# A change to a kernel

A Trainium2 kernel in Tile for eight cores. Each change is traced through the code before it is run; then its result is given, and at the end why.

## The inputs

From the reference program:

~~~python
D_MODEL = 1024
BATCH = 1
SEQ = 512
DEPTH = 1
PLE_DIM = 256
RET_HEADS = 4
RET_QK_DIM = 128
RET_V_DIM = 256
RET_QK_WIDTH = RET_HEADS * RET_QK_DIM
RET_V_WIDTH = RET_HEADS * RET_V_DIM
RET_CHUNK = 128
ROPE_BASE = 10000.0
CONV_CH = D_MODEL
CONV_WIDTH = 31
N_EXPERTS = 32
TOP_K = 4
D_FF = D_MODEL
SWIGLU_LIMIT = 7.0
SWIGLU_ALPHA = 1.702
MOE_BLOCK = 128
EPS = 1e-6
IN_WIDTHS = (RET_QK_WIDTH, RET_QK_WIDTH, RET_V_WIDTH, RET_V_WIDTH, CONV_CH, CONV_CH, D_MODEL, D_MODEL)
IN_WIDTH = 2 * RET_QK_WIDTH + 2 * RET_V_WIDTH + 2 * CONV_CH + 2 * D_MODEL
kernel_name = "hybrid_retention_conformer_moe_block"
_drawn_inputs = setup_float32
def setup_float32(seed: int = 0) -> dict:
    key = jax.random.key(0)
    ks = jax.random.split(key, 24)
    f32 = jnp.float32
    L, D = DEPTH, D_MODEL
    def nrm(k, shape, fan_in):
        return jax.random.normal(k, shape, f32) * (fan_in ** -0.5)
    def gain(k, shape):
        return 1.0 + 0.02 * jax.random.normal(k, shape, f32)
    def small(k, shape):
        return 0.01 * jax.random.normal(k, shape, f32)
    return {
        "x": jax.random.normal(ks[0], (BATCH, SEQ, D), f32),
        "p": jax.random.normal(ks[1], (DEPTH, BATCH, SEQ, PLE_DIM), f32),
        "g_mix": gain(ks[2], (L, D)),
        "w_in": nrm(ks[3], (L, D, IN_WIDTH), D),
        "ret_gn_w": gain(ks[4], (L, RET_V_WIDTH)),
        "w_ret_out": nrm(ks[5], (L, RET_V_WIDTH, D), RET_V_WIDTH),
        "w_dw": nrm(ks[6], (L, CONV_WIDTH, CONV_CH), CONV_WIDTH),
        "b_dw": small(ks[7], (L, CONV_CH)),
        "conv_ln_w": gain(ks[8], (L, CONV_CH)),
        "conv_ln_b": small(ks[9], (L, CONV_CH)),
        "w_conv_out": nrm(ks[10], (L, CONV_CH, D), CONV_CH),
        "b_conv_out": small(ks[11], (L, D)),
        "w_o": nrm(ks[12], (L, D, D), D),
        "g_ffn": gain(ks[13], (L, D)),
        "w_router": nrm(ks[14], (L, D, N_EXPERTS), D),
        "b_router": small(ks[15], (L, N_EXPERTS)),
        "w_gu": nrm(ks[16], (L, N_EXPERTS, D, 2 * D_FF), D),
        "b_gu": small(ks[17], (L, N_EXPERTS, 2 * D_FF)),
        "w_down": nrm(ks[18], (L, N_EXPERTS, D_FF, D), D_FF),
        "b_down": small(ks[19], (L, N_EXPERTS, D)),
        "g_ple": gain(ks[20], (L, D)),
        "w_ple_gate": nrm(ks[21], (L, D, D), D),
        "w_ple_proj": nrm(ks[22], (L, PLE_DIM, D), PLE_DIM),
        "g_final": gain(ks[23], (D,)),
    }
def setup_float32(seed=0):
    import zlib
    import numpy as np
    out = dict(_drawn_inputs(seed))
    spreads = {}
    factors = {'ret_gn_w': 2.815,
     'conv_ln_b': 3.869,
     'b_gu': 8.0,
     'b_down': 8.0,
     'g_ple': 140.208,
     'g_final': 24.608,
     'b_dw': 3.156,
     'b_conv_out': 2.849}
    for name, (base, spread) in spreads.items():
        noise = np.random.default_rng([zlib.crc32(name.encode()), seed]).standard_normal(out[name].shape)
        drawn = base * np.exp(spread * noise) if base else spread * noise
        out[name] = __import__('jax').numpy.asarray(drawn.astype(out[name].dtype))
    for name, factor in factors.items():
        out[name] = (out[name] * factor).astype(out[name].dtype)
    return out
def setup_inputs():
    return {k: jnp.asarray(v).astype(jnp.bfloat16) for k, v in setup_float32(0).items()}
~~~

## The kernel

This version passes the check below. Parts that the changes do not touch are left out, as marked.

~~~python
import numpy as np
from concourse import mybir, bass
BF = mybir.dt.bfloat16
F16 = mybir.dt.float16
F32 = mybir.dt.float32
I32 = mybir.dt.int32
ALU = mybir.AluOpType
ACTF = mybir.ActivationFunctionType
GROUPS = [list(range(8))]
CAP = 112
NTAP = 23
EPS = 1e-6
def input_shard_spec():
    c = ("core_a", "core_b", "hbm")
    return {
        "w_gu": (None, c, None, None),
        "b_gu": (None, c, None),
        "w_down": (None, c, None, None),
        "p": (None, None, c, None),
        "ret_gn_w": (None, c),
        "conv_ln_w": (None, c),
        "conv_ln_b": (None, c),
# ... lines 23 to 29 left out
def _consts():
# ... lines 31 to 38 left out
    tri = (r[:, None] < r[None, :]).astype(np.float32)
    ones = np.ones((128, 128))
    iota = np.broadcast_to(r[None, :] + 1, (128, 128))
    cb = np.concatenate([ident, tri, ones, iota, cosf, sinf], 1).astype(np.float16)
    h = np.arange(4, dtype=np.float64)
    lg = np.log1p(-np.exp2(-5.0 - h))
# ... lines 45 to 47 left out
class _InOrder:
    def __init__(self, tc):
        self.tc, self.eng = tc, tc.nc.tensor
        self.last = self.bb = None
    def pin(self, i):
        self.tc.keep_in_program_order(i)
        bb = self.tc.nc.cur_bb
        if self.last is not None and self.bb is bb:
            self.tc.add_manual_dep(
                i.ins, self.last.ins.name,
                mybir.DependencyInfo(mybir.DependencyClass.NoSync, mybir.DependencyReason.DATA), reason="issue order")
        self.last, self.bb = i, bb
        return i
    def matmul(self, *a, **k):
        return self.pin(self.eng.matmul(*a, **k))
    def transpose(self, *a, **k):
        return self.pin(self.eng.transpose(*a, **k))
def kernel(tc, ins, outs):
# ... lines 66 to 73 left out
    from contextlib import ExitStack
    es, es2 = ExitStack(), ExitStack()
    with es:
        cp = es.enter_context(tc.sbuf_pool(name="cp", bufs=1))
        wp = es.enter_context(tc.sbuf_pool(name="wp", bufs=1))
        sp = es.enter_context(tc.sbuf_pool(name="sp", bufs=2))
        pp = es.enter_context(tc.psum_pool(name="pp", bufs=1))
        def mm_tile(name, shape=(128, 512), dtype=F32):
            return pp.tile(list(shape), dtype, name=name, tag="mm", bufs=4)
        def tp_tile(name, shape=(128, 512), dtype=F16):
            return pp.tile(list(shape), dtype, name=name, tag="tp", bufs=2)
        def ac_tile(name, shape=(128, 512), dtype=F32):
            return pp.tile(list(shape), dtype, name=name, tag="ac", bufs=2)
        def t1(name, shape=(128, 512), dtype=F16):
            return sp.tile(list(shape), dtype, name=name, tag="t1", bufs=8)
        def t2(name, shape=(128, 512), dtype=F32):
            return sp.tile(list(shape), dtype, name=name, tag="t2", bufs=4)
        def big(name, shape, dtype=BF):
            return wp.tile(list(shape), dtype, name=name, tag="big16", bufs=8)
        def after(i, j):
            tc.add_manual_dep(
                i.ins, j.ins.name,
                mybir.DependencyInfo(mybir.DependencyClass.NoSync, mybir.DependencyReason.DATA), reason="issue order")
        chain, hold = [], []
        def wdma(o, i):
            ins_ = nc.sync.dma_start(out=o, in_=i)
            if chain:
                after(ins_, chain[-1])
            if len(chain) >= 4:
                tc.add_manual_dep(
                    ins_.ins, chain[-4].ins.name,
                    mybir.DependencyInfo(mybir.DependencyClass.Sync, mybir.DependencyReason.DATA),
                    reason="bound the loads in flight")
            if hold:
                tc.add_manual_dep(
                    ins_.ins, hold.pop().ins.name,
                    mybir.DependencyInfo(mybir.DependencyClass.Sync, mybir.DependencyReason.DATA),
                    reason="behind an exchange")
            chain.append(ins_)
            if len(chain) > 8:
                small()
            return ins_
        zt = cp.tile([128, 128], BF, name="zt")
        nc.vector.memset(zt[:], 0.0)
        def warm_pe(n):
            t = tp_tile("warm", (128, 512), F32)
            for _ in range(n):
                pe.matmul(t[:].rearrange("p (a b) -> p a b", a=4), lhsT=zt[:],
                          rhs=zt[:].unsqueeze(1).to_broadcast([128, 4, 128]), start=True, stop=True)
        warm_pe(12)
        xx = big("xx", (128, 8192), F16)
        x_sb = xx[:, 0:4096].bitcast(BF).rearrange("p (a b) -> p a b", a=4)
        cosf, sinf, dec = xx[:, 4096:4608], xx[:, 4608:5120], xx[:, 5120:5632]
        cpad, qT, kT = xx[:, 5632:6174], xx[:, 6176:6688], xx[:, 6688:7200]
        v_sb = xx[:, 7200:7712].rearrange("p (a b) -> p a b", a=4)
        v1 = xx[0:40, 7712:7840].bitcast(BF)
        v2 = cp.tile([128, 128], BF, name="v2")
        bdwb = xx[:, 7968:8096].bitcast(BF)
        win = big("win", (128, 8, 8, 128))
        hd = big("hd", (128, 8192), F16)
        hT = hd[:, 0:4096].rearrange("p (a b) -> p a b", a=8)
        v3 = hd[0:4, 8064:8192].bitcast(BF)
        dg = hd[:, 4096:4096 + 31 * 128].rearrange("p (a b) -> p a b", a=31)
        cb = cp.tile([128, 3 * 128 + 128], F16, name="cb")
        ident, tri, ones = cb[:, 0:128], cb[:, 128:256], cb[:, 256:384]
        iota = cb[:, 384:384 + CAP]
        warm = cp.tile([128, 1], F32, name="warm")
        nc.vector.memset(warm[:], 0.0)
        nc.scalar.activation(out=warm[:], in_=warm[:], func=ACTF.Sigmoid)
        for k in range(2):
            nc.sync.dma_start(out=x_sb[:, k, :], in_=ins["x"][0, k * 128:(k + 1) * 128, :])
        nc.sync.dma_start(out=cb[:], in_=cb_d[:, 0:512])
        for k in range(2, 4):
            nc.sync.dma_start(out=x_sb[:, k, :], in_=ins["x"][0, k * 128:(k + 1) * 128, :])
        nc.scalar.dma_start(out=v1[0:8, :], in_=ins["g_mix"][0, :].rearrange("(a b) -> a b", b=128))
        nc.scalar.dma_start(out=v1[8:39, :], in_=ins["w_dw"][0, :, :])
        nc.scalar.dma_start(out=bdwb[0:1, :], in_=ins["b_dw"][0:1, :])
        hoff = (pid // 2) * 128
        offs = [4096 + pid * 128, 3072 + pid * 128, hoff, 512 + hoff, 1024 + pid * 128,
                2048 + pid * 128, 5120 + pid * 128, 6144 + pid * 128]
        for b in range(8):
            wdma(win[:, b, :, :],
                 ins["w_in"][0, :, bass.ds(offs[b], 128)].rearrange("(j p) c -> p j c", p=128))
            if b == 1:
                nc.sync.dma_start(out=xx[:, 4096:5120], in_=cb_d[:, 512:1536])
        smalls = [(dec, dec_d[bass.ds(pid // 2, 1), :, :].rearrange("a p c -> p (a c)"))]
        smalls += [(v3[i:i + 1, :], ins[nm][0:1, :])
                   for i, nm in enumerate(("ret_gn_w", "conv_ln_w", "conv_ln_b", "b_conv_out"))]
        smalls.append((v2[0:64, :], ins["b_gu"][0, :, :].rearrange("e (a b) -> (e a) b", b=128)))
        def small():
            if smalls:
                o, i = smalls.pop(0)
                nc.sync.dma_start(out=o, in_=i)
        wsm = cp.tile([128, 4096], BF, name="wsm", tag="wsm", bufs=1)
        wrc = []
        for q, nm in enumerate(("w_ret_out", "w_conv_out")):
            t = wsm[:, q * 1024:q * 1024 + 1024].rearrange("p (a b) -> p a b", a=8)
            wdma(t, ins[nm][0, :, :].rearrange("(j p) c -> p j c", p=128))
            wrc.append(t)
        wo = wsm[:, 2048:3072]
        wdma(wo, ins["w_o"][0, :, :])
        wgu, wdn = [], []
        def load_expert(e, first=0, stop=24):
            todo = []
            if first == 0:
                gs = [big(f"wgu{e}{hf}", (128, 2, 2, 8, 256)) for hf in range(2)]
                wgu.append(gs)
                wdn.append(big(f"wdn{e}", (128, 4, 8, 256)))
            for hf in range(2):
                for u in range(2):
                    for i in range(2):
                        c0 = u * 1024 + (hf * 2 + i) * 256
                        for jj in range(2):
                            todo.append((wgu[e][hf][:, u, i, jj * 4:jj * 4 + 4, :],
                                         ins["w_gu"][0, e, jj * 512:jj * 512 + 512, c0:c0 + 256]))
            for c in range(4):
                for jj in range(2):
                    todo.append((wdn[e][:, c, jj * 4:jj * 4 + 4, :],
                                 ins["w_down"][0, e, jj * 512:jj * 512 + 512, c * 256:c * 256 + 256]))
            for o, i in todo[first:stop]:
                wdma(o, i.rearrange("(j p) c -> p j c", p=128))
        s8 = lambda name, shape, dtype=F16: cp.tile(list(shape), dtype, name=name, tag="s8", bufs=4)
        xown = cp.tile([128, 512], BF, name="xown")
        gffn = cp.tile([128, 512], BF, name="gffn")
        gple = cp.tile([128, 512], BF, name="gple")
        gfin = cp.tile([128, 512], BF, name="gfin")
        wr = cp.tile([128, 8, 32], BF, name="wr")
        br = cp.tile([64, 32], BF, name="br")
        pairm = cp.tile([128, 128], F32, name="pairm")
        bdn = cp.tile([32, 1024], BF, name="bdn")
        pown = cp.tile([64, 256], BF, name="pown")
        late = []
        hq = lambda ap: ap.rearrange("p (h q c) -> p h q c", h=2, q=2)
        hc = lambda ap: ap.rearrange("p (h c) -> p h c", h=2)
        for q in range(2):
            sl = slice(q * 64, q * 64 + 64)
            smalls.append((hc(xown[sl, :]), hq(ins["x"][0, bass.ds(pid * 64, 64), :])[:, :, q, :]))
            for t_, g_ in ((gffn, ins["g_ffn"][0:1, :]), (gple, ins["g_ple"][0:1, :]),
                           (gfin, ins["g_final"][:].unsqueeze(0))):
                (smalls if t_ is gffn else late).append(
                    (hc(t_[sl, :]), hq(g_)[:, :, q, :].to_broadcast([64, 2, 256])))
        smalls.append((wr[:], ins["w_router"][0, :, :].rearrange("(j p) c -> p j c", p=128)))
        smalls.append((br[:], ins["b_router"][0:1, :].to_broadcast([64, 32])))
        for h in range(2):
            nc.vector.tensor_tensor(out=pairm[:, h * 64:h * 64 + 64], in0=ident[:, 0:64], in1=ident[:, 64:128],
                                    op=ALU.add)
        late.append((bdn[:], ins["b_down"][0, :, :]))
        late.append((pown[:], ins["p"][0, 0, :, :]))
        identb = cp.tile([128, 128], BF, name="identb")
        nc.vector.tensor_copy(identb[:], ident)
        nhalf = cp.tile([128, 1], F32, name="nhalf")
        nc.vector.memset(nhalf[:], -0.5)
        ss = cp.tile([128, 4], F32, name="ss")
        rs = cp.tile([128, 4], F32, name="rs")
        drs = t1("drs", (128, 4, 128))
        for k in range(4):
            if k % 2 == 0:
                jk = t2("junk_a", (128, 1024), F16)
                nc.scalar.activation(out=jk[:], in_=x_sb[:, k, :], func=ACTF.Square, accum_out=ss[:, k:k + 1])
            else:
                jk2 = t2("junk_v", (128, 1024), F16)
                nc.vector.scalar_tensor_tensor(out=jk2[:], in0=x_sb[:, k, :], scalar=1.0, in1=x_sb[:, k, :],
                                               op0=ALU.mult, op1=ALU.mult, accum_out=ss[:, k:k + 1])
            if k % 2 == 1:
                q = slice(k - 1, k + 1)
                nc.vector.tensor_scalar(out=rs[:, q], in0=ss[:, q], scalar1=1.0 / 1024, scalar2=EPS,
                                        op0=ALU.mult, op1=ALU.add)
                nc.gpsimd.tensor_tensor(out=rs[:, q], in0=rs[:, q], in1=nhalf[:].to_broadcast([128, 2]), op=ALU.pow)
                for kk in (k - 1, k):
                    nc.vector.tensor_scalar(out=drs[:, kk, :], in0=ident, scalar1=rs[:, kk:kk + 1],
# ... lines 244 to 246 left out
        vec = cp.tile([128, 40], F32, name="vec")
        nc.vector.tensor_copy(vec[:, 0:39], ps[:, 0:39])
        gm, wdw = vec[:, 0:8], vec[:, 8:39]
        for j in range(8):
            pt = mm_tile("ps_t")
            for k in range(4):
                pe.matmul(pt[:, k * 128:(k + 1) * 128], lhsT=x_sb[:, k, j * 128:(j + 1) * 128],
                                 rhs=drs[:, k, :], start=True, stop=True)
            if j % 2 == 0:
                last_v = nc.vector.tensor_scalar(out=hT[:, j, :], in0=pt[:], scalar1=gm[:, j:j + 1], scalar2=None,
                                        op0=ALU.mult)
            else:
                last_a = nc.scalar.activation(out=hT[:, j, :], in_=pt[:], func=ACTF.Copy, scale=gm[:, j:j + 1])
        load_expert(0)
        nc.vector.memset(cpad[:, 0:30], 0.0)
        for w in range(NTAP):
            if w % 3 == 2:
                i_ = nc.scalar.activation(out=dg[:, w, :], in_=ident, func=ACTF.Copy, scale=wdw[:, w:w + 1])
            else:
                i_ = nc.vector.tensor_scalar(out=dg[:, w, :], in0=ident, scalar1=wdw[:, w:w + 1], scalar2=None,
                                             op0=ALU.mult)
            after(i_, last_a if w % 3 == 2 else last_v)
        def proj(b):
            t = mm_tile(f"pj{b}")
            for j in range(8):
                pe.matmul(t[:], lhsT=win[:, b, j, :], rhs=hT[:, j, :], start=(j == 0), stop=(j == 7))
            return t
        def projT(b):
            t = mm_tile(f"pjT{b}", (128, 4, 128))
            for tt in range(4):
                for j in range(8):
                    pe.matmul(t[:, tt, :], lhsT=hT[:, j, tt * 128:(tt + 1) * 128], rhs=win[:, b, j, :],
                                     start=(j == 0), stop=(j == 7))
            return t
        def rot(t, o):
            raw = t1("rraw")
            nc.scalar.activation(out=raw[:], in_=t[:], func=ACTF.Copy)
            c_ = t1("rc")
            s_ = t1("rsn")
            nc.vector.tensor_tensor(out=c_[:], in0=raw[:], in1=cosf, op=ALU.mult)
            nc.vector.tensor_tensor(out=s_[0:64, :], in0=raw[64:128, :], in1=sinf[64:128, :], op=ALU.mult)
            nc.vector.tensor_tensor(out=s_[64:128, :], in0=raw[0:64, :], in1=sinf[0:64, :], op=ALU.mult)
            nc.vector.tensor_tensor(out=o, in0=c_[:], in1=s_[:], op=ALU.add)
        sgc = cp.tile([128, 8, 24], F32, name="sgc")
        sgo = cp.tile([128, 8, 24], F32, name="sgo")
        CA = s8("CA", (128, 8, 512))
        ZA = s8("ZA", (128, 8, 512))
        X1 = s8("X1", (128, 2, 8, 256))
        H2 = s8("H2", (128, 2, 8, 256))
        WG = cp.tile([128, 4, 32], F16, name="WG")
        MG = cp.tile([128, 4, 32], F16, name="MG")
        cc = es2.enter_context(tc.collective(
            replica_groups=GROUPS, shared_outs=[t[:] for t in (sgc, sgo, CA, ZA, X1, MG, H2, WG)], sems=10))
        free = list(cc.sems)
        def send(o, i, **kw):
            recv = free.pop(0)
            inc = cc.remote_dma_broadcast_einops(o, i, remote_sem=recv, **kw)
            cc.wait_inc(recv, inc, acquire=[o])
        mo_last = []
        def moments(sg, nm, behind=None):
            mv = cp.tile([128, 4, 2], F32, name="mv" + nm)
            for k in range(4):
                i_ = nc.vector.bn_aggr(out=mv[:, k, :], in_=sg[:, :, k * 6:k * 6 + 6])
                if behind is not None and k == 0:
                    after(i_, behind)
            rr = cp.tile([128, 4], F32, name="rr" + nm)
            mo_last.append(nc.vector.tensor_scalar(out=rr[:], in0=mv[:, :, 1], scalar1=EPS, scalar2=None, op0=ALU.add))
            nc.gpsimd.tensor_tensor(out=rr[:], in0=rr[:], in1=nhalf[:].to_broadcast([128, 4]), op=ALU.pow)
            return mv, rr
        pb = proj(0)
        sgb = t1("sgb")
        nc.scalar.activation(out=sgb[:], in_=pb[:], func=ACTF.Sigmoid)
        pa = proj(1)
        nc.vector.tensor_tensor(out=cpad[:, 30:542], in0=pa[:], in1=sgb[:], op=ALU.mult)
# ... lines 321 to 324 left out
        for w in range(NTAP, 31):
            tap = cpad[:, w:w + 512]
            if w == NTAP:
                nc.vector.tensor_scalar(out=cacc[:], in0=tap, scalar1=wdw[:, w:w + 1], scalar2=None, op0=ALU.mult)
            else:
                nc.vector.scalar_tensor_tensor(out=csum[:] if w == 30 else cacc[:], in0=tap, scalar=wdw[:, w:w + 1],
                                               in1=cacc[:], op0=ALU.mult, op1=ALU.add)
        pc = ac_tile("pc", (128, 4, 128))
        pe.matmul(pc[:], lhsT=ones[0:1, :], rhs=bdwb[0:1, :].unsqueeze(1).to_broadcast([1, 4, 128]),
                  start=True, stop=False)
        for k in range(4):
            for w in range(NTAP):
# ... lines 337 to 340 left out
        stc = cp.tile([128, 4, 6], F32, name="stc")
# ... lines 342 to 346 left out
        pv = projT(4)
        nc.scalar.activation(out=v_sb, in_=pv[:], func=ACTF.Copy)
        ps = tp_tile("ps_v3", (128, 4), BF)
        pe.transpose(ps[:], v3, identb[0:4, 0:4])
        vec3 = cp.tile([128, 4], F32, name="vec3")
# ... lines 352 to 354 left out
        for jt in range(4):
            n = 512 - 128 * jt
            t = mm_tile("psc") if jt < 2 else tp_tile("psc2", (128, 512), F32)
            pe.matmul(t[:, 0:n], lhsT=kT[:, jt * 128:(jt + 1) * 128], rhs=qT[:, jt * 128:512],
                             start=True, stop=True)
            s = t1(f"sc{jt}", (128, n))
            last_sc = nc.vector.tensor_tensor(out=s[:], in0=t[:, 0:n], in1=dec[:, 0:n], op=ALU.mult)
            sc.append(s)
        mvc, rrc = moments(sgc, "c", last_sc)
        cn = t1("cn", (128, 4, 128))
# ... lines 365 to 368 left out
        sgg = t1("sgg", (128, 4, 128))
        nc.scalar.activation(out=sgg[:], in_=pg[:], func=ACTF.Sigmoid)
        po = ac_tile("po", (128, 4, 128))
        for i in range(4):
            for jt in range(i + 1):
                pe.matmul(po[:, i, :], lhsT=sc[jt][:, (i - jt) * 128:(i - jt + 1) * 128], rhs=v_sb[:, jt, :],
                                 start=(jt == 0), stop=(jt == i))
        sto = cp.tile([128, 4, 6], F32, name="sto")
# ... lines 377 to 386 left out
        csg = t1("csg")
        nc.scalar.activation(out=csg[:], in_=pct[:], func=ACTF.Sigmoid, scale=lnw, bias=lnb)
        sm = []
        for b in (6, 7):
            pm = proj(b)
            t = t1(f"sm{b}")
            nc.scalar.activation(out=t[:], in_=pm[:], func=ACTF.Sigmoid)
            sm.append(t)
        warm_pe(6)
        sgp = cp.tile([128, 2, 24], F32, name="sgp")
        i_ = nc.vector.tensor_copy(sgp[:], sgo[:, bass.ds((vpid // 2) * 2, 2), :])
# ... lines 398 to 408 left out
        nc.vector.tensor_tensor(out=z[:], in0=z[:], in1=sgg[:], op=ALU.mult)
        pzt = tp_tile("ps_zt")
        for k in range(4):
            pe.transpose(pzt[:, k * 128:(k + 1) * 128], z[:, k, :], ident)
        zT = t1("zT")
        nc.vector.tensor_scalar(out=zT[:], in0=pzt[:], scalar1=gnw, scalar2=None, op0=ALU.mult)
        send(ZA[:], zT[:], repeat="R p f -> S p R f")
        load_expert(1)
        ps = tp_tile("ps_v2", (128, 64), BF)
        pe.transpose(ps[:], v2[0:64, :], identb[0:64, 0:64])
        bgu = cp.tile([128, 4, 16], F32, name="bgu")
        nc.vector.tensor_copy(bgu[:].rearrange("p a b -> p (a b)"), ps[:])
        bup1 = cp.tile([128, 4, 8], F32, name="bup1")
        nc.vector.tensor_scalar(out=bup1[:], in0=bgu[:, :, 8:16], scalar1=1.0, scalar2=None, op0=ALU.add)
        def rowmm(t, lhs, rhs, n):
            for j in range(n):
                for q in range(2):
                    pe.matmul(hc(t[q * 64:q * 64 + 64, :]), lhsT=lhs(j), rhs=hq(rhs(j))[:, :, q, :],
                              start=(j == 0), stop=(j == n - 1))
        def ymm(q, src):
            t = mm_tile(f"py{q}")
            for r in range(8):
                pe.matmul(t[:], lhsT=wrc[q][:, r, :], rhs=src[:, r, :], start=(r == 0), stop=(r == 7))
            return t
        warm_pe(8)
        yc = ymm(1, CA)
        mx2 = t1("mx2")
        nc.vector.scalar_tensor_tensor(out=mx2[:], in0=yc[:], scalar=bco, in1=sm[1][:], op0=ALU.add, op1=ALU.mult)
        warm_pe(15)
        yr = ymm(0, ZA)
        mx1 = t1("mx1", (128, 4, 8, 16))
        mix = t1("mix", (128, 4, 8, 16))
        tk = lambda t: t[:].rearrange("c (s k p) -> c k s p", s=8, k=4)
        for k in range(4):
            nc.vector.tensor_tensor(out=mx1[:, k, :, :], in0=tk(yr)[:, k, :, :], in1=tk(sm[0])[:, k, :, :],
                                    op=ALU.mult)
            nc.vector.tensor_tensor(out=mix[:, k, :, :], in0=mx1[:, k, :, :], in1=tk(mx2)[:, k, :, :], op=ALU.add)
        mixw = mix[:].rearrange("c k s p -> c k (s p)")
        PO = hd[:, 4096:8192].rearrange("p (h q k c) -> p h q k c", h=2, q=2, k=4)
        A2A = dict(rearrange="R (S p) j f -> S (j p) R f", sizes={"p": 16})
        for h in range(2):
            for k in range(4):
                t = mm_tile("pwo")
                pe.matmul(t[:], lhsT=mixw[:, k, :], rhs=wo[:, h * 512:h * 512 + 512], start=True, stop=True)
                i_ = t[:].rearrange("p (q c) -> p q c", q=2)
                if k % 2 == 1 and h * 4 + k != 7:
                    nc.vector.tensor_copy(PO[:, h, :, k, :], i_)
                else:
                    nc.scalar.activation(out=PO[:, h, :, k, :], in_=i_, func=ACTF.Copy)
            send(X1[:, h], PO[:, h].rearrange("p q k c -> p (q k) c"), **A2A)
        warm_pe(17)
        x1 = t2("x1")
        x1g = t1("x1g")
        jk1 = t1("junk_r")
        s1 = cp.tile([128, 2], F32, name="s1")
        for h in range(2):
# ... lines 465 to 468 left out
            nc.vector.tensor_tensor(out=x1[:, cs], in0=pw[:], in1=xown[:, cs], op=ALU.add)
            nc.scalar.activation(out=jk1[:, cs], in_=x1[:, cs], func=ACTF.Square, accum_out=s1[:, h:h + 1])
            nc.vector.tensor_tensor(out=x1g[:, cs], in0=x1[:, cs], in1=gffn[:, cs], op=ALU.mult)
        def rms_of(s, nm, up=1.0):
            t = tp_tile("ps_rms", (128, 1), F32)
            n = s.shape[1]
            for c in range(n):
                pe.matmul(t[:], lhsT=pairm[:], rhs=s[:, c:c + 1], start=(c == 0), stop=(c == n - 1))
            v = cp.tile([128, 1], F32, name=nm + "v")
            nc.vector.tensor_scalar(out=v[:], in0=t[:], scalar1=1.0 / 1024 / up ** 2, scalar2=EPS / up ** 2, op0=ALU.mult,
                                    op1=ALU.add)
            r = cp.tile([128, 1], F32, name=nm + "r")
            nc.gpsimd.tensor_tensor(out=r[:], in0=v[:], in1=nhalf[:], op=ALU.pow)
            return r
        warm_pe(3)
        r1 = rms_of(s1, "r1")
        x1n = t1("x1n")
# ... lines 486 to 488 left out
        def send_h2(h):
            send(H2[:, h], x1n[:, h * 256:h * 256 + 256], repeat="R (j p) f -> S (R p) j f", sizes={"p": 16})
        send_h2(0)
        def to_T(src, nm):
            pt = tp_tile("ps_xt", (128, 4, 128))
            for jj in range(4):
                pe.transpose(pt[:, jj, :], src[:, jj * 128:(jj + 1) * 128], ident)
            o = t1(nm, (128, 4, 128))
            nc.vector.tensor_copy(o[:], pt[:])
            return o
        def dch(jj, q):
            return jj // 2 * 4 + q * 2 + jj % 2
        x1T = to_T(x1g, "x1T")
        warm_pe(4)
        pl = tp_tile("ps_l", (64, 32), F32)
        for j in range(8):
            pe.matmul(pl[:], lhsT=x1T[:, j % 4, (j // 4) * 64:(j // 4) * 64 + 64], rhs=wr[:, dch(j % 4, j // 4), :],
                             start=(j == 0), stop=(j == 7))
        lg = cp.tile([64, 32], F32, name="lg")
        nc.vector.scalar_tensor_tensor(out=lg[:], in0=pl[:], scalar=r1[0:64, :], in1=br[:], op0=ALU.mult,
                                       op1=ALU.add)
        m8 = cp.tile([64, 8], F32, name="m8")
        nc.vector.max(out=m8[:], in_=lg[:])
        msk = cp.tile([64, 32], F16, name="msk")
# ... lines 513 to 515 left out
        for e in range(2, 4):
            load_expert(e)
        smalls.extend(late)
        wpg = big("wpg", (128, 8, 1024))
        wpp = big("wpp", (128, 2, 1024))
        wdma(wpp[:], ins["w_ple_proj"][0, :, :].rearrange("(j p) c -> p j c", p=128))
        while smalls:
            small()
        for jj in range(4):
            wdma(wpg[:, 2 * jj:2 * jj + 2, :],
                 ins["w_ple_gate"][0, jj * 256:(jj + 1) * 256, :].rearrange("(j p) c -> p j c", p=128))
        abank = [ac_tile(f"abank{i}", (128, 4, 128)) for i in range(2)]
        pbank = [mm_tile(f"pbank{i}", (128, 4, 128)) for i in range(4)]
        for t in abank + pbank:
            pe.matmul(t[:], lhsT=zt[:], rhs=zt[:].unsqueeze(1).to_broadcast([128, 4, 128]), start=True, stop=True)
        warm_pe(3)
        zc = cp.tile([64, 32], F32, name="zc")
        nc.vector.tensor_scalar(out=zc[:], in0=lg[:], scalar1=m8[:, 0:1], scalar2=None, op0=ALU.subtract)
        sa = cp.tile([64, 32], F32, name="sa")
        sb_ = cp.tile([64, 32], F32, name="sb_")
        nc.scalar.activation(out=sa[:], in_=zc[:], func=ACTF.Sigmoid)
        nc.scalar.activation(out=sb_[:], in_=zc[:], func=ACTF.Sigmoid, scale=-1.0)
        nc.vector.reciprocal(out=sb_[:], in_=sb_[:])
        nc.vector.tensor_tensor(out=sa[:], in0=sa[:], in1=sb_[:], op=ALU.mult)
        wsum = cp.tile([64, 1], F32, name="wsum")
# ... lines 541 to 543 left out
        W = cp.tile([64, 32], F16, name="W")
        nc.vector.tensor_scalar(out=W[:], in0=sa[:], scalar1=wsum[:], scalar2=None, op0=ALU.mult)
        send(WG[:], W[:], repeat="R (k p) f -> S (R p) k f", sizes={"p": 16})
        es2.close()
        M4 = cp.tile([128, 4, 4], F16, name="M4")
        nc.vector.tensor_copy(M4[:], MG[:, :, bass.ds(vpid * 4, 4)])
# ... lines 550 to 558 left out
        pos = cp.tile([128, 16], F32, name="pos")
        nc.vector.scalar_tensor_tensor(out=pos[:], in0=pp_[:, 0:16], scalar=1.0, in1=f2(M4), op0=ALU.add, op1=ALU.mult)
        cnt = cp.tile([1, 4], I32, name="cnt")
        nc.vector.tensor_scalar(out=cnt[:], in0=pp_[0:1, 16:20], scalar1=1.0, scalar2=float(CAP), op0=ALU.max,
                                op1=ALU.min)
        over = cp.tile([1, 2], I32, name="over")
        omax = cp.tile([1, 1], F32, name="omax")
        nc.vector.tensor_reduce(out=omax[:], in_=pp_[0:1, 16:20], axis=mybir.AxisListType.X, op=ALU.max)
        nc.vector.tensor_scalar(out=over[:, 0:1], in0=omax[:], scalar1=float(CAP), scalar2=None, op0=ALU.is_gt)
        W4 = cp.tile([128, 4, 4], F16, name="W4")
        nc.vector.tensor_copy(W4[:], WG[:, :, bass.ds(vpid * 4, 4)])
        shreg = [nc.tensor.shape_register(e) for e in range(4)]
        _, nrow = nc.values_load_multi_w_load_instructions(
            cnt[0:1, 0:4], engines=[mybir.EngineType.PE], min_val=1, max_val=CAP,
            skip_runtime_bounds_check_because="clamped to [1, CAP] where the counts are made")
        def load_count(e):
            nc.tensor.move_shape([shreg[e]], [[(1, nrow[e])]])
        GG = cp.tile([128, 4096], BF, name="GG", tag="wsm", bufs=1)
        G = GG[:, 0:2048].rearrange("p (a b c) -> p a b c", a=4, b=4)[:, :, :, 0:CAP]
        GT = GG[0:CAP, 2048:4096].bitcast(F16).rearrange("p (a b c) -> p a b c", a=4, b=4)
        wsl = cp.tile([CAP, 4], F32, name="wsl")
# ... lines 580 to 586 left out
        def flat(t):
            return t[:].rearrange("p a b -> p (a b)")
        def cw(e, ap):
            return ap.shape_from_register(shreg[e])
        def gather(e):
            load_count(e)
            xe = sp.tile([128, 8, CAP], BF, name="xe", tag="xa", bufs=4)
# ... lines 594 to 604 left out
        def slots():
            pw_ = tp_tile("ps_w", (CAP, 4), F32)
            for e in range(4):
                for k in range(4):
                    pe.matmul(pw_[:, e:e + 1], lhsT=G[:, e, k, :], rhs=W4[:, k, e:e + 1], start=(k == 0), stop=(k == 3))
            nc.vector.tensor_copy(wsl[:], pw_[:])
        def turn_g(e):
            pgt = tp_tile("ps_gt", (CAP, 4, 128), BF)
            for k in range(4):
                pe.transpose(pgt[:, k, :], G[:, e, k, :], identb)
            nc.scalar.activation(out=GT[:, e, :, :], in_=pgt[:], func=ACTF.Copy)
        acts = {}
        def gate_up(e, xe, fq, between=None):
            if fq == 0:
                acts[e] = sp.tile([128, 8, CAP], BF, name="act", tag="xa", bufs=4)
# ... lines 620 to 645 left out
        def down(e, act, h):
            t = abank[h]
            for d in range(4):
                for f in range(8):
                    pe.matmul(cw(e, t[:, d, 0:CAP]),
                                     lhsT=wdn[e][:, h * 2 + d // 2, f, (d % 2) * 128:(d % 2) * 128 + 128],
                                     rhs=cw(e, act[:, f, :]), start=(f == 0), stop=(f == 7))
            yT = sp.tile([128, 4, CAP], BF, name="yT", tag="yT", bufs=2)
            if h == 0:
                nc.vector.tensor_copy(yT[:], t[:, :, 0:CAP])
            else:
                nc.scalar.activation(out=yT[:], in_=t[:, :, 0:CAP], func=ACTF.Copy)
            return yT
        def turn(e, yT, h):
            p = tp_tile("pyt", (CAP, 4, 128), BF)
            for d in range(4):
                pe.transpose(p[:, d, :], yT[:, d, :], identb)
            if h == 0:
                nc.vector.tensor_scalar(out=yb[:, e, h, :], in0=p[:].rearrange("p a b -> p (a b)"),
                                        scalar1=wsl[:, e:e + 1], scalar2=None, op0=ALU.mult)
            else:
                nc.scalar.activation(out=yb[:, e, h, :], in_=p[:].rearrange("p a b -> p (a b)"), func=ACTF.Copy,
                                     scale=wsl[:, e:e + 1])
        def combine(es_, cmb, add, h, banks=None):
            for k in range(4):
                t = flat(banks[k] if banks else (abank + [pbank[0], pbank[3]])[k])
                o = cmb[:, h, :, k, :]
                pe_add = add and k % 2 == 1
                n = len(es_) + (1 if pe_add else 0)
                for i, e in enumerate(es_):
                    pe.matmul(t, lhsT=GT[:, e, k, :], rhs=yb[:, e, h, :],
                                     start=(i == 0), stop=(i == n - 1))
                tq = t.rearrange("p (q c) -> p q c", q=2)
                if pe_add:
                    pe.matmul(tq, lhsT=ident, rhs=o, start=False, stop=True)
                if k % 2 == 1:
                    nc.scalar.activation(out=o, in_=tq, func=ACTF.Copy)
                elif add:
                    nc.vector.tensor_tensor(out=o, in0=tq, in1=o, op=ALU.add)
                else:
                    nc.vector.tensor_copy(o, tq)
        cmb = s8("cmb", (128, 2, 2, 4, 256))
        X2 = s8("X2", (128, 2, 8, 256))
        oload, (ovr,) = nc.values_load_multi_w_load_instructions(
            over[0:1, 0:1], min_val=0, max_val=1,
            skip_runtime_bounds_check_because="the result of a comparison")
        oload = {i.ins.engine: i for i in oload}
        def overflow():
            xo, to, wf = big("xo", (128, 8192), F16), big("to", (128, 8192), F16), big("wf", (128, 8192))
            xT = xo[:, 0:4096].rearrange("p (a b) -> p a b", a=8)
            ac = xo[:, 4096:8192].rearrange("p (a b) -> p a b", a=8)
            gc, uc, sg_ = (to[:, i * 512:i * 512 + 512] for i in range(3))
            xs = to[:, 2048:3072].rearrange("p (a b) -> p a b", a=4)
            ak = to[:, 3072:4096].rearrange("p (a b) -> p a b", a=8)
            wov = to[:, 4096:4128].bitcast(F32)
            bs, we = to[:, 4128:4132].bitcast(F32), to[:, 4132:4134].bitcast(F32)
            wg_ = wf[:, 0:2048].rearrange("p (u j c) -> p u j c", u=2, j=8)
            wd_ = wf[:, 2048:4096].rearrange("p (j c) -> p j c", j=8)
            nc.vector.tensor_scalar(out=wov, in0=pos[:], scalar1=float(CAP), scalar2=None, op0=ALU.is_gt)
            nc.vector.tensor_tensor(out=wov, in0=wov, in1=W4[:].rearrange("p a b -> p (a b)"), op=ALU.mult)
            t = flat(abank[0])
            with tc.For_i(0, 4, 1) as i:
                nc.vector.tensor_copy(xs.unsqueeze(1), H2[:].rearrange("p h (q k) c -> p (h q) k c", q=2)
                                      [:, bass.ds(i, 1), :, :])
                pt = tp_tile("ps_o", (128, 2, 4, 128))
                for c in range(2):
                    for k in range(4):
                        pe.transpose(pt[:, c, k, :], xs[:, k, c * 128:c * 128 + 128], ident)
                nc.vector.tensor_copy(xT[:, bass.ds(i * 2, 2), :], pt[:].rearrange("p c k t -> p c (k t)"))
            with tc.For_i(0, 4, 1) as e:
                with tc.For_i(0, 8, 1) as f:
                    for u in range(2):
                        nc.sync.dma_start(out=wg_[:, u, :, :],
                                          in_=ins["w_gu"][0, bass.ds(e, 1), :, bass.ds(f * 128 + u * 1024, 128)]
                                          .rearrange("a (j p) c -> p (a j) c", p=128))
                    nc.vector.tensor_copy(bs[:, 0:1].unsqueeze(1), bgu[:, bass.ds(e, 1), bass.ds(f, 1)])
                    nc.vector.tensor_copy(bs[:, 1:2].unsqueeze(1), bup1[:, bass.ds(e, 1), bass.ds(f, 1)])
                    for u in range(2):
                        for j in range(8):
                            pe.matmul(flat(pbank[u]), lhsT=wg_[:, u, j, :], rhs=xT[:, j, :],
                                      start=(j == 0), stop=(j == 7))
                    nc.vector.tensor_scalar(out=gc, in0=flat(pbank[0]), scalar1=bs[:, 0:1], scalar2=7.0,
                                            op0=ALU.add, op1=ALU.min)
                    nc.scalar.activation(out=uc, in_=flat(pbank[1]), func=ACTF.Identity, bias=bs[:, 1:2])
                    nc.scalar.activation(out=sg_, in_=gc, func=ACTF.Sigmoid, scale=1.702)
                    nc.vector.tensor_scalar(out=uc, in0=uc, scalar1=8.0, scalar2=-6.0, op0=ALU.min, op1=ALU.max)
                    nc.vector.tensor_tensor(out=sg_, in0=gc, in1=sg_, op=ALU.mult)
                    nc.vector.tensor_tensor(out=ac[:, bass.ds(f, 1), :], in0=uc.unsqueeze(1), in1=sg_.unsqueeze(1),
                                            op=ALU.mult)
                with tc.For_i(0, 4, 1) as c:
                    nc.sync.dma_start(out=wd_, in_=ins["w_down"][0, bass.ds(e, 1), :, bass.ds(c * 256, 256)]
                                      .rearrange("a (j p) c -> p (a j) c", p=128))
                    with tc.For_i(0, 4, 1) as k:
                        nc.vector.tensor_copy(ak, ac[:, :, bass.ds(k * 128, 128)])
                        nc.vector.tensor_copy(we, wov[:, bass.ds(k * 4 + e, 1)])
                        for f in range(8):
                            pe.matmul(t[:, 0:256], lhsT=ak[:, f, :], rhs=wd_[:, f, :], start=(f == 0), stop=(f == 7))
                        o = cmb[:].rearrange("p h q k c -> p (h q k) c")[:, bass.ds(c * 4 + k, 1), :]
                        nc.vector.scalar_tensor_tensor(out=o, in0=t[:, 0:256].unsqueeze(1), scalar=we, in1=o,
                                                       op0=ALU.mult, op1=ALU.add)
        FG = big("FG", (128, 2, 8, 256))
# ... lines 747 to 749 left out
        turn_g(0)
        warm_pe(3)
        after(oload[mybir.EngineType.DVE], last_g[0])
        after(xev[0], oload[mybir.EngineType.DVE])
        after(xev[1], oload[mybir.EngineType.Activation])
        after(oload[mybir.EngineType.SP], chain[-1])
        def next_gather(e):
            xe[e] = gather(e)
        gate_up(0, xe[0], 0)
        gate_up(0, xe[0], 1, lambda: next_gather(1))
        slots()
        WT = cp.tile([32, 64], F16, name="WT")
        pwt = tp_tile("ps_wt", (32, 64))
        pe.transpose(pwt[:], W[:], ident[0:64, 0:64])
        nc.vector.tensor_copy(WT[:], pwt[:])
        for e in range(1, 4):
            gate_up(e, xe[e], 0, (lambda: combine([0, 1], cmb, False, 0, abank + pbank[2:4])) if e == 3 else None)
            y[e - 1] = [down(e - 1, acts[e - 1], 0)]
            turn_g(e)
            y[e - 1].append(down(e - 1, acts[e - 1], 1))
            gate_up(e, xe[e], 1, (lambda: next_gather(e + 1)) if e < 3 else
                    (lambda: combine([0, 1], cmb, False, 1, abank + pbank[0:2])))
            for h in range(2):
                turn(e - 1, y[e - 1][h], h)
        for h in range(2):
            combine([2], cmb, True, h)
        x2 = [flat(pbank[1 + h])[:, 0:256] for h in range(2)]
        pgt2 = flat(pbank[0])
        x2n = t1("x2n")
        x2T = t1("x2T", (128, 4, 128))
        jk = t1("junk_r")
        s2 = cp.tile([128, 2], F32, name="s2")
        y[3] = [down(3, acts[3], h) for h in range(2)]
        with tc.If(ovr > 0):
            overflow()
        cc = es2.enter_context(tc.collective(replica_groups=GROUPS, shared_outs=[X2[:], FG[:]], sems=4))
        free = list(cc.sems)
        turn(3, y[3][0], 0)
        pbd = flat(pbank[2])
        rowmm(pbd, lambda j: WT[:], lambda j: bdn[:], 1)
        turn(3, y[3][1], 1)
        ppt = flat(pbank[1])[:, 0:64].bitcast(BF).rearrange("p (a b) -> p a b", a=2)
        for jj in range(2):
            pe.transpose(ppt[:, jj, :], pown[:, jj * 128:(jj + 1) * 128], identb[0:64, 0:64])
        for h in range(2):
            combine([3], cmb, True, h)
            send(X2[:, h], cmb[:, h].rearrange("p q k c -> p (q k) c"), **A2A)
        xb = t2("xb")
        nc.vector.tensor_tensor(out=xb[:], in0=pbd[:], in1=x1[:], op=ALU.add)
        xhi, xlo = t1("xhi"), t1("xlo")
        nc.vector.tensor_copy(xhi[:], xb[:])
        nc.vector.tensor_tensor(out=xlo[:], in0=xb[:], in1=xhi[:], op=ALU.subtract)
        pT = cp.tile([128, 2, 64], BF, name="pT")
        nc.scalar.activation(out=pT[:], in_=ppt[:], func=ACTF.Copy)
        ppj = abank[1]
        rowmm(flat(ppj), lambda j: pT[:, j, :], lambda j: wpp[:, j, :], 2)
        pj = cp.tile([128, 512], F16, name="pj")
        nc.scalar.activation(out=pj[:], in_=flat(ppj), func=ACTF.Copy)
        for h in range(2):
            cs = slice(h * 256, h * 256 + 256)
            pe.matmul(x2[h], lhsT=ident, rhs=xhi[:, cs], start=True, stop=False)
            pe.matmul(x2[h], lhsT=ident, rhs=xlo[:, cs], start=False, stop=False)
        def arrive(h):
            cs = slice(h * 256, h * 256 + 256)
            for r in range(8):
                pe.matmul(x2[h], lhsT=ident, rhs=X2[:, h, r, :], start=False, stop=(r == 7))
            nc.vector.scalar_tensor_tensor(out=x2n[:, cs], in0=x2[h], scalar=1.0 / 256, in1=gple[:, cs],
                                           op0=ALU.mult, op1=ALU.mult)
            nc.scalar.activation(out=jk[:, cs], in_=x2[h], func=ACTF.Square, accum_out=s2[:, h:h + 1])
        def turn_x2(h):
            pt = tp_tile("ps_xt", (128, 2, 128))
            for jj in range(2):
                pe.transpose(pt[:, jj, :], x2n[:, (h * 2 + jj) * 128:(h * 2 + jj + 1) * 128], ident)
            nc.vector.tensor_copy(x2T[:, h * 2:h * 2 + 2, :], pt[:])
        def gate(h):
            for jj in (h * 2, h * 2 + 1):
                for p_ in range(2):
                    for q in range(2):
                        pe.matmul(hc(pgt2[q * 64:q * 64 + 64, :]), lhsT=x2T[:, jj, p_ * 64:p_ * 64 + 64],
                                  rhs=hq(wpg[:, dch(jj, p_), :])[:, :, q, :],
                                  start=(jj == 0 and p_ == 0), stop=(jj == 3 and p_ == 1))
        warm_pe(4)
        arrive(0)
        turn_x2(0)
        arrive(1)
        gate(0)
        turn_x2(1)
        r2 = rms_of(s2, "r2", 256.0)
        gate(1)
        gt = t1("gt")
        x3 = t2("x3")
        x3g = t2("x3g")
        s3 = cp.tile([128, 2], F32, name="s3")
        for c in range(2):
            cs = slice(c * 256, c * 256 + 256)
            nc.scalar.activation(out=gt[:, cs], in_=pgt2[:, cs], func=ACTF.Sigmoid, scale=r2[:])
            nc.vector.tensor_tensor(out=gt[:, cs], in0=gt[:, cs], in1=pj[:, cs], op=ALU.mult)
            nc.vector.tensor_tensor(out=x3[:, cs], in0=x2[c], in1=gt[:, cs], op=ALU.add)
            nc.scalar.activation(out=jk[:, cs], in_=x3[:, cs], func=ACTF.Square, accum_out=s3[:, c:c + 1])
        for c in range(2):
            cs = slice(c * 256, c * 256 + 256)
            nc.vector.tensor_tensor(out=x3g[:, cs], in0=x3[:, cs], in1=gfin[:, cs], op=ALU.mult)
        r3 = rms_of(s3, "r3")
        fin = t1("fin", dtype=BF)
        for h in range(2):
            lo, mid, hi = h * 256, h * 256 + 160, h * 256 + 256
            nc.vector.tensor_scalar(out=fin[:, lo:mid], in0=x3g[:, lo:mid], scalar1=r3[:], scalar2=None, op0=ALU.mult)
            nc.scalar.activation(out=fin[:, mid:hi], in_=x3g[:, mid:hi], func=ACTF.Copy, scale=r3[:])
            send(FG[:, h], fin[:, lo:hi], repeat="R p f -> S p R f")
        es2.close()
        ov = out[0, :, :].rearrange("(r p) (h q c) -> q h p r c", p=64, h=2, q=2)
        for h in range(2):
            for q in range(2):
                eng = nc.sync if q == 0 else nc.scalar
                eng.dma_start(out=ov[q, h], in_=FG[q * 64:q * 64 + 64, h])
~~~

## The check

Each version is built for the chip and then run in the instruction-level simulator with its race detector on. The run must end, and the outputs must be finite and agree with the reference within bounds. A version can fail by a data race, a semaphore race, a deadlock, NaN or inf, wrong values, a read of memory that it has not written, or a refusal by the build. The simulator fills memory that was never written with NaN and refuses most reads of bytes that still belong to an earlier tile. Tile gives a tile its slot at its first write; tiles of one tag take their slots in the order in which the code first writes them, while other ready work may be reordered; a deadlock over slots is found when the kernel is built.

## Change 1, to the kernel above

~~~diff
--- before.py
+++ after.py
@@ -115,11 +115,12 @@
             return ins_
         zt = cp.tile([128, 128], BF, name="zt")
         nc.vector.memset(zt[:], 0.0)
+        zf = zt[:].bitcast(F32)
         def warm_pe(n):
             t = tp_tile("warm", (128, 512), F32)
-            for _ in range(n):
-                pe.matmul(t[:].rearrange("p (a b) -> p a b", a=4), lhsT=zt[:],
-                          rhs=zt[:].unsqueeze(1).to_broadcast([128, 4, 128]), start=True, stop=True)
+            for _ in range((n + 3) // 4):
+                pe.matmul(t[0:64, :].rearrange("p (a b) -> p a b", a=8), lhsT=zf,
+                          rhs=zf.unsqueeze(1).to_broadcast([128, 8, 64]), start=True, stop=True)
         warm_pe(12)
         xx = big("xx", (128, 8192), F16)
         x_sb = xx[:, 0:4096].bitcast(BF).rearrange("p (a b) -> p a b", a=4)
@@ -128,6 +129,7 @@
         v_sb = xx[:, 7200:7712].rearrange("p (a b) -> p a b", a=4)
         v1 = xx[0:40, 7712:7840].bitcast(BF)
         v2 = cp.tile([128, 128], BF, name="v2")
+        grow = xx[:, 0:1024].bitcast(BF)
         bdwb = xx[:, 7968:8096].bitcast(BF)
         win = big("win", (128, 8, 8, 128))
         hd = big("hd", (128, 8192), F16)
@@ -210,8 +212,9 @@
             smalls.append((hc(xown[sl, :]), hq(ins["x"][0, bass.ds(pid * 64, 64), :])[:, :, q, :]))
             for t_, g_ in ((gffn, ins["g_ffn"][0:1, :]), (gple, ins["g_ple"][0:1, :]),
                            (gfin, ins["g_final"][:].unsqueeze(0))):
-                (smalls if t_ is gffn else late).append(
-                    (hc(t_[sl, :]), hq(g_)[:, :, q, :].to_broadcast([64, 2, 256])))
+                if t_ is not gffn:
+                    late.append((hc(t_[sl, :]), hq(g_)[:, :, q, :].to_broadcast([64, 2, 256])))
+        smalls.append((grow[0:1, :], ins["g_ffn"][0:1, :]))
         smalls.append((wr[:], ins["w_router"][0, :, :].rearrange("(j p) c -> p j c", p=128)))
         smalls.append((br[:], ins["b_router"][0:1, :].to_broadcast([64, 32])))
         for h in range(2):
@@ -430,6 +433,11 @@
             for r in range(8):
                 pe.matmul(t[:], lhsT=wrc[q][:, r, :], rhs=src[:, r, :], start=(r == 0), stop=(r == 7))
             return t
+        pgf = ac_tile("pgf")
+        for q in range(2):
+            pe.matmul(hc(pgf[q * 64:q * 64 + 64, :]), lhsT=ones[0:1, 0:64], rhs=hq(grow[0:1, :])[:, :, q, :],
+                      start=True, stop=True)
+        nc.scalar.activation(out=gffn[:], in_=pgf[:], func=ACTF.Copy)
         warm_pe(8)
         yc = ymm(1, CA)
         mx2 = t1("mx2")
@@ -773,6 +781,10 @@
                 turn(e - 1, y[e - 1][h], h)
         for h in range(2):
             combine([2], cmb, True, h)
+        with tc.If(ovr > 0):
+            overflow()
+        cc = es2.enter_context(tc.collective(replica_groups=GROUPS, shared_outs=[X2[:], FG[:]], sems=4))
+        free = list(cc.sems)
         x2 = [flat(pbank[1 + h])[:, 0:256] for h in range(2)]
         pgt2 = flat(pbank[0])
         x2n = t1("x2n")
@@ -780,10 +792,6 @@
         jk = t1("junk_r")
         s2 = cp.tile([128, 2], F32, name="s2")
         y[3] = [down(3, acts[3], h) for h in range(2)]
-        with tc.If(ovr > 0):
-            overflow()
-        cc = es2.enter_context(tc.collective(replica_groups=GROUPS, shared_outs=[X2[:], FG[:]], sems=4))
-        free = list(cc.sems)
         turn(3, y[3][0], 0)
         pbd = flat(pbank[2])
         rowmm(pbd, lambda j: WT[:], lambda j: bdn[:], 1)
@@ -828,12 +836,12 @@
                         pe.matmul(hc(pgt2[q * 64:q * 64 + 64, :]), lhsT=x2T[:, jj, p_ * 64:p_ * 64 + 64],
                                   rhs=hq(wpg[:, dch(jj, p_), :])[:, :, q, :],
                                   start=(jj == 0 and p_ == 0), stop=(jj == 3 and p_ == 1))
-        warm_pe(4)
+        warm_pe(3)
         arrive(0)
+        arrive(1)
         turn_x2(0)
-        arrive(1)
+        turn_x2(1)
         gate(0)
-        turn_x2(1)
         r2 = rms_of(s2, "r2", 256.0)
         gate(1)
         gt = t1("gt")
~~~

### Trace

**Step 1. The diff, hunk by hunk.**
- `warm_pe`: the operand becomes `zf`, an F32 view of `zt`; the output is `t[0:64, :]` and the trip count `(n + 3) // 4`. Tag "tp".
- `grow = xx[:, 0:1024].bitcast(BF)`: a new view over the first quarter of `x_sb`, tag "big16".
- `smalls`: two broadcast loads into `gffn` go, and one load of `grow[0:1, :]` comes.
- New `pgf`, tag "ac": two matmuls from `ones` and `grow`, then a ScalarE copy into `gffn`.
- `tc.If(ovr > 0)` and the second `tc.collective` move ahead of `down(3, ...)`. This touches `abank`, `pbank`, `cmb`, big16 slots, `X2`, `FG` and four semaphores.
- Tail: `warm_pe(3)`, with `arrive(1)` ahead of `turn_x2(0)` and `turn_x2(1)` ahead of `gate(0)`.

**Step 2. `warm_pe` operands.** `zt` is [128, 128] BF, 256 bytes per partition, so `zf` is [128, 64] F32. `lhsT=zf` gives K=128 and M=64. `rhs` is [128, 8, 64], 512 columns. The output `t[0:64, :]` viewed with `a=8` is [64, 8, 64] fp32, 2048 bytes, one bank. The Trainium skill gives 512 moving columns for all dtypes and one bank per matmul, so both limits hold exactly. An fp32 matmul is already used in `rms_of` with `pairm`. The trips are 3 for n=12, 2 for 6 and 8, 4 for 15, 5 for 17, 1 for 3 and 4. The bytes are zeros from `nc.vector.memset(zt[:], 0.0)`.

Could a later tp tile have needed zeros in partitions 64 to 127? Printed tp tiles are written before they are read: `ps_zt` by four transposes, `psc2` read only in `0:n`, `pyt` by four transposes, `ps_rms` by the `pairm` products. The bytes would also be an earlier tile's. Nothing reads the warm tile itself.

**Step 3. When `grow` is written.** `small()` runs from `wdma` once `len(chain) > 8`. The eight `win` loads give length 8 and pop nothing. `w_ret_out`, `w_conv_out` and `w_o` pop `dec`, `v3[0]` and `v3[1]`. The list was 6 entries plus `xown`, `xown`, `grow`, `wr`, `br`, which is 11, so 8 remain. `load_expert(0)` makes 24 loads and pops `v3[2]`, `v3[3]`, `v2`, `xown`, `xown`, `grow`, `wr`, `br`. `grow` therefore goes with its sixth load.

Does that overwrite live `x_sb`? `grow` covers F16 elements 0 to 1023, which is `x_sb[:, 0, :]`, on partition 0. Its printed readers are the `Square` for k=0 and the `ps_t` matmuls for j=0 to 7, all written before `load_expert(0)`. Both views belong to tile `xx`, so the DMA is ordered behind those reads. `xown` is loaded from `ins["x"]`, not from `x_sb`. Lines 244 to 246 are left out. The last printed reader is the j=7 matmul, which precedes the load.

**Step 4. Can that wait stall the sync queue in a cycle?** The `grow` DMA waits for the `ps_t` matmuls. Those need `x_sb`, `drs`, `gm` and mm slots; `x_sb` and `cb` were issued earlier on sync, and `v1` comes on the scalar queue. Mm slots are freed by the VectorE and ScalarE writes of `hT`. None of these waits on a DMA behind `grow`, so only time is lost.

**Step 5. Longer life of `xx` and the big16 slots.** First writes run `xx`, `win`, `hd`, three tiles of expert 0, and two of expert 1; that fills 8. `wdn1` is the ninth and needs `xx` or `win` back. Formerly `xx` was free after the retention reads; now the `pgf` matmuls read it after `load_expert(1)` in the text. Suppose `wdn1` had to wait for `xx`: would `pgf` wait for `wdn1`? `pgf` follows the `z` and `v2` transposes on TensorE. Its inputs are `ones` and `grow`, and the load of `grow` is long issued. `v2` was popped in `load_expert(0)`. The small list is empty by then, so no needed load sits behind `wdn1`. There is no cycle, whichever slot it takes.

**Step 6. The `pgf` matmuls.** `lhsT=ones[0:1, 0:64]` is F16, and `rhs=hq(grow[0:1, :])[:, :, q, :]` is BF [1, 2, 256]. The `pc` matmul already pairs F16 `ones` with BF `bdwb` at K=1. Outputs are partitions 0 to 63 and 64 to 127 of one bank, each 512 columns. Both have `start=True`; the Trainium skill's PSUM page clears bits per bank and per written quadrant, and these quadrants differ, so neither clears the other. Both use the row tile at partition 0.

Values: `gffn[q*64 + s, h*256 + c] = g_ffn[h*512 + q*256 + c]`, the same index as the removed broadcast. A product with 1.0 and a return to BF is exact. Only partition 0 of `grow` is read, exactly the row loaded. `pgf` covers all 128 partitions before the copy, and the copy precedes `x1g`, the printed reader of `gffn`. For its ac slot, `pc` and `po` are both consumed on the path to `z`, which TensorE has already transposed.

**Step 7. The moved `If`: PSUM and `cmb`.** `overflow()` writes `abank[0]`, `pbank[0]` and `pbank[1]`. Before it, `combine([2], ...)` has read `abank`, `pbank[0]` and `pbank[3]` into `cmb`. After it, `down(3)` writes `abank` from `start=(f == 0)`. `acts[3]` is in tag "xa" and is not touched inside. `cmb` accumulates experts 0 to 2, then the overflow, then expert 3, as before.

`down` writes only the counted columns but reads `0:CAP`. Do the rest hold finite data of the same tile? `abank` was zero-filled by full-width matmuls and later written by `combine`; on the overflow path `abank[0]` receives finite products in columns 0 to 255. The `yb` rows of unused slots are multiplied by `wsl`, a sum over `G`; how `G` is filled is left out, though stale finite columns were already present there.

**Step 8. Slots inside the moved `If`.** `wdn3` now lives across the block, along with `wpp` and `wpg`. `xo`, `to` and `wf` bring that to six. `wgu3` is finished with `gate_up(3, ...)`, and `hd` with its sends. Even a big16 `yb`, whose allocation is left out, would make seven of eight. `FG` is taken by the collective after the block, when those three are done.

Does `shreg[3]` survive? `load_count(3)` runs in `gather(3)`, before the `If`; no printed line in `overflow()` moves a shape register, and its matmuls have plain shapes. The Trainium skill does not say more about shape registers across a branch.

**Step 9. The moved collective.** The first one closes at `es2.close()` after WG. The second opens after the `If`, with `X2` and `FG`. Its four sends, two of X2 and two of FG, take `sems=4` in unchanged order. `X2` uses tag "s8" with `CA`, `ZA`, `X1`, `H2` and `cmb` before it among the tiles whose allocation is printed; `CA` and `ZA` are dead after `ymm` and `X1` once `x1` is formed, so `cmb`, `X2` and even an s8 `yb`, whose allocation is left out, have slots while `H2` is still held. `down(3)` between opening and sending touches neither shared tile.

**Step 10. The tail.** `arrive(0)` ends in `pbank[1]`, and `arrive(1)` in `pbank[2]`. `turn_x2(0)` reads `x2n[:, 0:256]`, written by `arrive(0)`, and `turn_x2(1)` the rest. `gate(0)` opens `pgt2` in `pbank[0]`; only `rms_of`, in a tp bank, lies between it and `gate(1)`. The t1 first writes stay `x2n`, `jk`, `x2T`. Waiting for the second half of X2 earlier on TensorE is safe, because both sends stand before `arrive(0)` and depend only on earlier work.

**Step 11. Weighing.** No certain fault was found. The riskiest new access is the `grow` load over `x_sb`; it closes with the `ps_t` matmuls written before `load_expert(0)` on the same tile. The residual doubt is `shreg[3]` used across the `If`. The forecast is that the version should pass.

Verdict before the run: it passes the check (chance of passing: 85 in 100).

### Result

The version passed the check.

## Why change 1 passed

A near version was refused by the build:

~~~text
ValueError: Not enough space for pool "sp" with 24.75 kb per partition, max_allocated=0 in MemoryType.SB. There was 24.25 kb per partition left
Pool allocated at kernel.py:94
~~~

From that version to this one:

~~~diff
--- before.py
+++ after.py
@@ -116,11 +116,10 @@
         zt = cp.tile([128, 128], BF, name="zt")
         nc.vector.memset(zt[:], 0.0)
+        zf = zt[:].bitcast(F32)
         def warm_pe(n):
             t = tp_tile("warm", (128, 512), F32)
             for _ in range((n + 3) // 4):
-                pe.matmul(t[:].rearrange("p (a b) -> p a b", a=4), lhsT=zf[:],
-                          rhs=zf[:].unsqueeze(1).to_broadcast([128, 4, 128]), start=True, stop=True)
-        zf = cp.tile([128, 128], F32, name="zf")
-        nc.vector.memset(zf[:], 0.0)
+                pe.matmul(t[0:64, :].rearrange("p (a b) -> p a b", a=8), lhsT=zf,
+                          rhs=zf.unsqueeze(1).to_broadcast([128, 8, 64]), start=True, stop=True)
         warm_pe(12)
         xx = big("xx", (128, 8192), F16)
@@ -131,4 +130,5 @@
         v1 = xx[0:40, 7712:7840].bitcast(BF)
         v2 = cp.tile([128, 128], BF, name="v2")
+        grow = xx[:, 0:1024].bitcast(BF)
         bdwb = xx[:, 7968:8096].bitcast(BF)
         win = big("win", (128, 8, 8, 128))
@@ -213,6 +213,7 @@
             for t_, g_ in ((gffn, ins["g_ffn"][0:1, :]), (gple, ins["g_ple"][0:1, :]),
                            (gfin, ins["g_final"][:].unsqueeze(0))):
-                (smalls if t_ is gffn else late).append(
-                    (hc(t_[sl, :]), hq(g_)[:, :, q, :].to_broadcast([64, 2, 256])))
+                if t_ is not gffn:
+                    late.append((hc(t_[sl, :]), hq(g_)[:, :, q, :].to_broadcast([64, 2, 256])))
+        smalls.append((grow[0:1, :], ins["g_ffn"][0:1, :]))
         smalls.append((wr[:], ins["w_router"][0, :, :].rearrange("(j p) c -> p j c", p=128)))
         smalls.append((br[:], ins["b_router"][0:1, :].to_broadcast([64, 32])))
@@ -433,4 +434,9 @@
                 pe.matmul(t[:], lhsT=wrc[q][:, r, :], rhs=src[:, r, :], start=(r == 0), stop=(r == 7))
             return t
+        pgf = ac_tile("pgf")
+        for q in range(2):
+            pe.matmul(hc(pgf[q * 64:q * 64 + 64, :]), lhsT=ones[0:1, 0:64], rhs=hq(grow[0:1, :])[:, :, q, :],
+                      start=True, stop=True)
+        nc.scalar.activation(out=gffn[:], in_=pgf[:], func=ACTF.Copy)
         warm_pe(8)
         yc = ymm(1, CA)
@@ -831,10 +837,10 @@
                                   rhs=hq(wpg[:, dch(jj, p_), :])[:, :, q, :],
                                   start=(jj == 0 and p_ == 0), stop=(jj == 3 and p_ == 1))
-        warm_pe(4)
+        warm_pe(3)
         arrive(0)
+        arrive(1)
         turn_x2(0)
-        arrive(1)
+        turn_x2(1)
         gate(0)
-        turn_x2(1)
         r2 = rms_of(s2, "r2", 256.0)
         gate(1)
~~~

The place where this change could most easily have broken is SBUF space. The near version declared a separate tile, `zf = cp.tile([128, 128], F32, name="zf")`, which is 128 × 4 = 512 bytes per partition in a `bufs=1` pool. The build then reported pool "sp" needing 24.75 kb with 24.25 kb left: short by 0.5 kb, exactly those 512 bytes. The rule behind the message: the SBUF pools that are open at the same time must fit together in a partition.

Here `zf = zt[:].bitcast(F32)` reuses the 256 bytes of `zt`, and `grow = xx[:, 0:1024].bitcast(BF)` reuses a finished part of `xx`, so neither new name takes space. Halving the columns to 64 is paid for by the shapes `t[0:64, :]` with `a=8` and `to_broadcast([128, 8, 64])`: 64 output partitions and 8 × 64 = 512 columns, one bank.

The `grow` load overwrites `x_sb[:, 0, :]` on partition 0. It is the sixth load popped during `load_expert(0)`, after the `ps_t` matmuls are written, and Tile orders it behind those reads of the same tile. The `pgf` copy fills all 128 partitions of `gffn` before `x1g` reads it. The moved `If` stands between reads of `abank` and `pbank` by `combine([2], cmb, True, h)` and their rewriting.

On a chip. No chip run of this version is shown, and a pass in the simulator leaves that open.

The trace in hindsight. Steps 3 and 6 decided the values and order; step 2 found that `zf` is a view with legal shapes. The trace never said that the views keep the space total unchanged, which is what the near version's refusal turns on.

Step 5 holds on recount: `xx`, `win`, `hd`, three tiles of expert 0 and two of expert 1 are eight, and `wdn1` is the ninth. Step 6 is loose in putting `pc` "on the path to `z`": by the printed names `pc` belongs to the convolution and only `po` leads to `z`, and the lines that read `pc` are left out. No number fails on recount.

Steps 3, 7 and 8 leaned on left-out lines (244 to 246, the filling of `G`, the allocation of `yb`). The pass settles the doubt over `shreg[3]` across the `If` only for the simulator and only for the path the run took; whether the run took the overflow arm is not shown.

To carry over. When a change adds constants or staging rows to a kernel whose SBUF is nearly full, check whether each new name is a tile or a view of existing bytes, and for a view, that the last reader of the old contents precedes the new write.
